# A change to a kernel

A Trainium2 kernel in Tile for eight cores. Each change is traced through the code before it is run; then its result is given, and at the end why.

## The inputs

From the reference program:

~~~python
D_MODEL = 1024
BATCH = 1
SEQ = 512
DEPTH = 1
CHUNK = 64
HEAD_DIM = 64
HA_Q = 8
HA_KV = 2
HA_GROUP = HA_Q // HA_KV
WINDOW = 128
WIN_CHUNKS = WINDOW // CHUNK
HB = 8
B_PAST_CHUNKS = 8
B_BAND = (B_PAST_CHUNKS + 1) * CHUNK
REL_CLIP = 256
T5_BUCKETS = 32
T5_MAX_DIST = 128
N_GROUPS = 4
EXPERTS_PER_GROUP = 8
EXPERT_FF = 256
TOP_K = 2
EPS = 1e-6
NEG = -1e30
N_BRANCH = 2
A_Q = HA_Q * HEAD_DIM
A_KV = HA_KV * HEAD_DIM
B_W = HB * HEAD_DIM
IN_COLS = A_Q + 2 * A_KV + 3 * B_W
SPLITS = (A_Q, A_Q + A_KV, A_Q + 2 * A_KV, A_Q + 2 * A_KV + B_W, A_Q + 2 * A_KV + 2 * B_W)
kernel_name = "hybrid_chunk_causal_swa_sink_relpos_hier_moe"
_drawn_inputs = setup_float32
def setup_float32(seed: int = 0) -> dict:
    key = jax.random.key(0)
    ks = jax.random.split(key, 24)
    f32 = jnp.float32
    nrm = lambda k, shape, scale: jax.random.normal(k, shape, f32) * scale
    L, D = DEPTH, D_MODEL
    return {
        "x": nrm(ks[0], (BATCH, SEQ, D), 1.0),
        "t5_table": nrm(ks[1], (T5_BUCKETS, HA_Q), 0.5),
        "mix_norm_g": 1.0 + nrm(ks[2], (L, D), 0.05),
        "w_in": nrm(ks[3], (L, D, IN_COLS), D ** -0.5),
        "attn_sinks": nrm(ks[4], (L, HA_Q), 0.5),
        "relpos_table": nrm(ks[5], (L, 2 * REL_CLIP + 1, HB), 0.5),
        "w_branch_a": nrm(ks[6], (L, A_Q, D), A_Q ** -0.5),
        "w_branch_b": nrm(ks[7], (L, B_W, D), B_W ** -0.5),
        "w_gate": nrm(ks[8], (L, D, N_BRANCH * D), D ** -0.5),
        "b_gate": nrm(ks[9], (L, N_BRANCH * D), 0.1),
        "w_out": nrm(ks[10], (L, D, D), D ** -0.5),
        "ffn_norm_g": 1.0 + nrm(ks[11], (L, D), 0.05),
        "w_router_group": nrm(ks[12], (L, D, N_GROUPS), D ** -0.5),
        "b_router_group": nrm(ks[13], (L, N_GROUPS), 0.01),
        "w_router_expert": nrm(ks[14], (L, D, N_GROUPS * EXPERTS_PER_GROUP), D ** -0.5),
        "b_router_expert": nrm(ks[15], (L, N_GROUPS * EXPERTS_PER_GROUP), 0.01),
        "w_expert_gate": nrm(ks[16], (L, N_GROUPS, EXPERTS_PER_GROUP, D, EXPERT_FF), D ** -0.5),
        "w_expert_up": nrm(ks[17], (L, N_GROUPS, EXPERTS_PER_GROUP, D, EXPERT_FF), D ** -0.5),
        "w_expert_down": nrm(ks[18], (L, N_GROUPS, EXPERTS_PER_GROUP, EXPERT_FF, D), EXPERT_FF ** -0.5),
        "final_norm_g": 1.0 + nrm(ks[19], (D,), 0.05),
    }
def setup_float32(seed=0):
    import zlib
    import numpy as np
    out = dict(_drawn_inputs(seed))
    spreads = {}
    factors = {'attn_sinks': 8.0, 'b_gate': 2.931, 'b_router_group': 10.859, 'b_router_expert': 3.198}
    for name, (base, spread) in spreads.items():
        noise = np.random.default_rng([zlib.crc32(name.encode()), seed]).standard_normal(out[name].shape)
        drawn = base * np.exp(spread * noise) if base else spread * noise
        out[name] = __import__('jax').numpy.asarray(drawn.astype(out[name].dtype))
    for name, factor in factors.items():
        out[name] = (out[name] * factor).astype(out[name].dtype)
    return out
def setup_inputs():
    return {k: jnp.asarray(v).astype(jnp.bfloat16) for k, v in setup_float32(0).items()}
~~~

## The kernel

This version passes the check below. Parts that the changes do not touch are left out, as marked.

~~~python
import numpy as np
import ml_dtypes
from concourse import bass, mybir
from concourse.libnrt import PhysicalAddress, logical_to_physical_core_id
from concourse.replica_groups import get_dma_mask_from_physical
BF = mybir.dt.bfloat16
F32 = mybir.dt.float32
I32 = mybir.dt.int32
G = [list(range(8))]
A8 = ("core_a", "core_b", "hbm")
ACT = mybir.ActivationFunctionType
ALU = mybir.AluOpType
AX = mybir.AxisListType
NEG = -1e30
EPS = 1e-6
CAP = 64
BIG = 2.0 ** 60
def input_shard_spec():
    return {
        "t5_table": (None, A8),
        "attn_sinks": (None, A8),
        "relpos_table": (None, None, A8),
        "w_gate": (None, None, A8),
        "b_gate": (None, A8),
    }
def t5_bucket(rel):
    n, ret = abs(rel), 16 if rel > 0 else 0
    return ret + (n if n < 8 else 8 + sum(n >= e for e in (12, 16, 23, 32, 46, 64, 91)))
def host_consts():
    hot = np.zeros((32, 384))
    for j in range(384):
        hot[t5_bucket(127 - j), j] = 1.0
    ident = np.eye(128)
    return [a.astype(ml_dtypes.bfloat16) for a in (np.concatenate([ident, ident[::-1]], axis=1), hot)]
def kernel(tc, ins, outs):
    nc = tc.nc
    out = outs[0]
    x = ins["x"]
    E = mybir.EngineType
    Sync, NoSync = mybir.DependencyClass.Sync, mybir.DependencyClass.NoSync
    with tc.sbuf_pool(name="sb", bufs=1) as pool, tc.psum_pool(name="ps", bufs=1) as pp:
        def sb(name, shape, dt=BF, tag=None, bufs=1):
            return pool.tile(list(shape), dt, name=name, tag=tag or name, bufs=bufs)
        def bank(name="m"):
            return pp.tile([128, 512], F32, name="m_" + name, tag="m", bufs=5)
        def obank(name):
            return pp.tile([128, 512], F32, name="o_" + name, tag="o", bufs=1)
        def tbank(name="t"):
            return pp.tile([128, 1024], BF, name="t_" + name, tag="t", bufs=2)
        def after(d, trig, why, cls=Sync):
            tc.add_manual_dep(d.ins, trig.ins.name, mybir.DependencyInfo(cls, mybir.DependencyReason.DATA), reason=why)
# ... lines 52 to 55 left out
        OG = [sb("OG%d" % i, [128, 8, 256]) for i in range(2)]
        shared = [gAll[:], oAll[:], Hall[0][:], mall[:], wall[:], Hall[1][:]] + [r[:] for r in recv] + [o[:] for o in OG] + [fall[:]]
        with tc.manual_schedule(engines={E.SP, E.PE, E.Activation, E.DVE, E.Pool}), \
# ... lines 59 to 61 left out
            def send(i, dst, src, **kw):
                inc[i] = cc.remote_dma_broadcast_einops(dst, src, remote_sem=sem[i], **kw)
                return cc.last_trigger
            def receive(i):
                cc.wait_inc(sem[i], inc[i], acquire=[shared[i]])
            def exchange(i, dst, src, **kw):
                t = send(i, dst, src, **kw)
                receive(i)
                return t
            c1, chot = host_consts()
            c1d, hotd = nc.inline_tensor(c1, name="kc1"), nc.inline_tensor(chot, name="khot")
            tiny = sb("tiny", [128, 2], F32)
            nc.vector.memset(tiny[:], 0.0)
            nc.scalar.activation(tiny[:, 1:2], tiny[:, 0:1], ACT.Exp)
            hot, t5, cI = sb("hot", [32, 384]), sb("t5", [32, 1]), sb("cI", [128, 256])
            nc.scalar.dma_start(out=hot[:], in_=hotd[:, :])
            nc.scalar.dma_start(out=t5[:], in_=ins["t5_table"][:, :])
            nc.scalar.dma_start(out=cI[:], in_=c1d[:, :])
            ident, flip = cI[:, 0:128], cI[:, 128:256]
            tab = ins["relpos_table"]
            ext = tc.dram_tile([768], BF, name="ext")
            nc.scalar.dma_start(out=ext[0:513], in_=tab[0, :, 0])
            xs = sb("xs", [128, 4, 1024], tag="big0")
            xv = x[0].rearrange("(t p) d -> p t d", p=128)
            for t in range(4):
                nc.sync.dma_start(out=xs[:, t, :], in_=xv[:, t, :])
            pid = nc.sync.partition_id()
            wq = sb("wq", [128, 8, 6, 64])
            w_in = ins["w_in"][0].rearrange("(k p) n -> p k n", p=128)
            r64 = pid * 64
            g64 = (pid // 4) * 64
            offs = (r64, r64 + 768, g64 + 512, r64 + 1280, g64 + 640, r64 + 1792)
            for i in (2, 3, 0, 1, 4, 5):
                off = offs[i]
                nc.sync.dma_start(out=wq[:, :, i, :], in_=w_in[:, :, bass.ds(off, 64)])
            wg = sb("wg", [128, 8, 256])
            smr = sb("smr", [18, 128])
            nc.gpsimd.dma_start(out=smr[0:8, :], in_=ins["mix_norm_g"][0].rearrange("(k p) -> k p", p=128))
            nc.gpsimd.dma_start(out=smr[16:18, :], in_=ins["b_gate"][0].rearrange("(k p) -> k p", p=128))
            nc.gpsimd.dma_start(out=smr[8:16, :], in_=ins["ffn_norm_g"][0].rearrange("(k p) -> k p", p=128))
            nc.gpsimd.dma_start(out=ext[513:768].unsqueeze(1), in_=tab[0, 512:513, :].broadcast_to([255, 1]))
            sinkr, row0 = sb("sinkr", [128, 1]), sb("row0", [128, 128])
            nc.gpsimd.memset(sinkr[:], 0.0)
            nc.gpsimd.dma_start(out=sinkr[0:1, :], in_=ins["attn_sinks"][:, :])
            nc.gpsimd.memset(row0[:], 0.0)
            nc.gpsimd.memset(row0[0:1, :], 1.0)
            mhalf = sb("mhalf", [128, 1], F32)
            nc.gpsimd.memset(mhalf[:], -0.5)
            warm = sb("warm", [128, 512])
            nc.vector.memset(warm[:], 0.0)
            def heat(n):
                wps = obank("warm")
                for _ in range(n):
                    nc.tensor.matmul(wps[:], lhsT=warm[:, 0:128], rhs=warm[:], start=True, stop=True)
            ss, rr = sb("ss", [128, 4], F32), sb("rr", [128, 4], F32)
            hn = sb("hn", [128, 4, 1024], tag="big1")
            hT = sb("hT", [128, 8, 512], tag="big2")
            junk, junkv = sb("junk", [128, 1024]), sb("junkv", [128, 1024], tag="gt", bufs=2)
            gT = sb("gT", [128, 18], F32)
            def square(t):
                if t:
                    nc.scalar.activation(junk[:], xs[:, t, :], ACT.Square, scale=1.0 / 32, accum_out=ss[:, t:t + 1])
                else:
                    nc.vector.scalar_tensor_tensor(junkv[:], xs[:, t, :], 1.0 / 1024, xs[:, t, :], op0=ALU.mult, op1=ALU.mult,
                                                   accum_out=ss[:, t:t + 1])
            def rstd(t):
                nc.gpsimd.tensor_scalar(rr[:, t:t + 1], ss[:, t:t + 1], EPS, None, op0=ALU.add)
                nc.gpsimd.tensor_tensor(rr[:, t:t + 1], rr[:, t:t + 1], mhalf[:], op=ALU.pow)
            heat(7)
            vps = bank("va")
            nc.tensor.matmul(vps[0:1, 0:384], lhsT=t5[:], rhs=hot[:], start=True, stop=True)
            square(0)
            rstd(0)
            va = sb("va", [1, 384])
            nc.vector.tensor_copy(va[:], vps[0:1, 0:384])
            vext = tc.dram_tile([384], BF, name="vext")
            nc.gpsimd.dma_start(out=vext[:].unsqueeze(0), in_=va[:])
            square(1)
            rstd(1)
            square(2)
            rstd(2)
            heat(2)
            smp = tbank("sm")
            nc.tensor.transpose(smp[:, 0:18], smr[:], ident[0:18, 0:18])
            nc.vector.tensor_copy(gT[:], smp[:, 0:18])
            square(3)
            rstd(3)
            TB, TA = sb("TB", [128, 512]), sb("TA", [128, 256])
            eap, vap = ext[:], vext[:]
            nc.sync.dma_start(out=TB[:], in_=bass.AP(tensor=eap.tensor, offset=eap.offset + 129, ap=[[1, 128], [1, 512]]))
            nc.sync.dma_start(out=TA[:], in_=bass.AP(tensor=vap.tensor, offset=vap.offset, ap=[[1, 128], [1, 256]]))
            nc.sync.dma_start(out=wg[:], in_=ins["w_gate"][0].rearrange("(k p) n -> p k n", p=128))
            hbg = sb("hbg", [128, 2], F32)
            nc.gpsimd.tensor_scalar(hbg[:], gT[:, 16:18], 0.5, None, op0=ALU.mult)
            nc.gpsimd.memset(TB[0:64, 0:64], NEG)
            nc.gpsimd.memset(TA[0:64, 0:64], NEG)
            nc.gpsimd.memset(TA[64:128, 128:256], NEG)
            nc.gpsimd.memset(TA[0:64, 192:256], NEG)
            identF, pair0 = sb("identF", [128, 128], F32), sb("pair", [128, 2, 64], F32)
            nc.gpsimd.tensor_copy(identF[:], ident)
            nc.gpsimd.tensor_tensor(pair0[:, 0], ident[:, 0:64], ident[:, 64:128], op=ALU.add)
            nc.gpsimd.tensor_scalar(pair0[:, 1], pair0[:, 0], 1.0 / 1024, None, op0=ALU.mult)
            nc.gpsimd.tensor_copy(pair0[:, 0], pair0[:, 1])
            quad, e256 = sb("quad", [128, 4, 32], F32), sb("e256", [128, 1], F32)
            for q in range(4):
                nc.gpsimd.tensor_tensor(quad[:, q], pair0[:, 0, 0:32], pair0[:, 0, 32:64], op=ALU.add)
            nc.gpsimd.memset(e256[:], EPS * 256)
            quad = quad[:].rearrange("p a b -> p (a b)")
            pair, identF = pair0[:].rearrange("p a b -> p (a b)"), identF[:]
            ones, tri, dup = sb("ones", [64, 128]), sb("tri", [64, 2, 64]), sb("dup", [64, 2, 64])
            iota = sb("iota", [128, 64, 4])
            nc.gpsimd.memset(ones[:], 1.0)
            for i in range(2):
                nc.gpsimd.affine_select(out=tri[:, i, :], in_=ones[:, 0:64], pattern=[[1, 64]], compare_op=ALU.is_ge, fill=0.0,
                                        base=0, channel_multiplier=-1)
                nc.gpsimd.tensor_scalar(dup[:, i, :], ident[0:64, 0:64], 1024.0, None, op0=ALU.mult)
            nc.gpsimd.iota(iota[:], pattern=[[1, 64], [0, 4]], base=1, channel_multiplier=0, allow_small_or_imprecise_dtypes=True)
            tri, dup, ones = tri[:].rearrange("p a b -> p (a b)"), dup[:].rearrange("p a b -> p (a b)"), ones[:]
            wab = sb("wab", [128, 8, 1024])
            d = nc.sync.dma_start(out=wab[0:64], in_=ins["w_branch_a"][0].rearrange("(r p) n -> p r n", p=64))
            nc.sync.dma_start(out=wab[64:128], in_=ins["w_branch_b"][0].rearrange("(r p) n -> p r n", p=64))
            wo = sb("wo", [128, 8, 1024])
            wov = ins["w_out"][0].rearrange("(k p) n -> p k n", p=128)
            xres, gg = sb("xres", [128, 512]), sb("gg", [128, 256])
            wre, wrg, rb = sb("wre", [128, 8, 32]), sb("wrg", [128, 8, 4]), sb("rb", [64, 36])
            for h in range(2):
                hs = slice(h * 64, h * 64 + 64)
                c = slice(h * 512, h * 512 + 512)
                nc.sync.dma_start(out=xres[hs, :], in_=x[0, bass.ds(pid * 64, 64), c])
            nc.sync.dma_start(out=wrg[:], in_=ins["w_router_group"][0].rearrange("(p k) n -> p k n", k=8))
            nc.sync.dma_start(out=wre[:], in_=ins["w_router_expert"][0].rearrange("(p k) n -> p k n", k=8))
            nc.sync.dma_start(out=rb[:, 0:4], in_=ins["b_router_group"][:, :].broadcast_to([64, 4]))
            nc.sync.dma_start(out=rb[:, 4:36], in_=ins["b_router_expert"][:, :].broadcast_to([64, 32]))
            nc.sync.dma_start(out=wo[:, 0:4], in_=wov[:, 0:4])
            wge, wue, wde = sb("wge", [128, 8, 4, 256]), sb("wue", [128, 8, 4, 256]), sb("wde", [128, 2, 4, 1024])
            def wload(name, e):
                dst = {"w_expert_gate": wge, "w_expert_up": wue, "w_expert_down": wde}[name]
                src = ins[name][0].rearrange("g e (k p) n -> (g e) p k n", p=128)
                return nc.sync.dma_start(out=dst[:, :, e, :], in_=src[bass.ds(pid * 4 + e, 1)].squeeze(0))
            wload("w_expert_gate", 0)
            nc.sync.dma_start(out=wo[:, 4:6], in_=wov[:, 4:6])
            for q in range(4):
                nc.sync.dma_start(out=gg[q * 32:q * 32 + 32, :],
                                  in_=ins["final_norm_g"][q * 256:q * 256 + 256].unsqueeze(0).broadcast_to([32, 256]))
            wr = sb("wr", [128, 8, 36])
            nc.gpsimd.tensor_scalar(wr[:, :, 0:4], wrg[:], BIG, None, op0=ALU.mult)
            nc.gpsimd.tensor_scalar(rb[:, 0:4], rb[:, 0:4], BIG, None, op0=ALU.mult)
            nc.gpsimd.tensor_copy(wr[:, :, 4:36], wre[:])
            gap = gT[:, 0:8].unsqueeze(2).broadcast_to([128, 8, 128])
            tps = {}
            def norm_a(t):
                nc.vector.tensor_scalar(hn[:, t, :], xs[:, t, :], rr[:, t:t + 1], None, op0=ALU.mult)
                ta = pp.tile([128, 1024], BF, name="xa", tag="m", bufs=5)
                tb = pp.tile([128, 1024], BF, name="xb", tag="m", bufs=5)
                tps[t] = (ta, tb)
                for k in range(8):
                    o = ta[:, k * 128:(k + 1) * 128] if k < 3 else tb[:, (k - 3) * 128:(k - 2) * 128]
                    nc.tensor.transpose(o, hn[:, t, k * 128:(k + 1) * 128], ident)
            def norm_b(t):
                cols = slice(t * 128, t * 128 + 128)
                ta, tb = tps[t]
                for k in range(3):
                    nc.scalar.activation(hT[:, k, cols], ta[:, k * 128:(k + 1) * 128], ACT.Copy, scale=gT[:, k:k + 1])
                nc.vector.tensor_tensor(hT[:, 3:, cols], tb[:, 0:640].rearrange("p (k n) -> p k n", n=128), gap[:, 3:, :], op=ALU.mult)
            qT, kT, vv = sb("qT", [128, 512]), sb("kT", [128, 512]), sb("vv", [128, 4, 128])
            pk = {}
            def kproj(t):
                if t % 2 == 0:
                    pk[0] = bank("k")
                o = pk[0][:, (t % 2) * 128:(t % 2) * 128 + 128]
                for k in range(8):
                    nc.tensor.matmul(o, lhsT=wq[:, k, 2:4, :], rhs=hT[:, k, t * 128:t * 128 + 128], start=k == 0, stop=k == 7)
                if t % 2:
                    nc.scalar.activation(kT[:, (t - 1) * 128:(t + 1) * 128], pk[0][:, 0:256], ACT.Copy)
            def qproj(t0, n):
                p = bank("q")
                cols = slice(t0 * 128, (t0 + n) * 128)
                for k in range(8):
                    nc.tensor.matmul(p[:, 0:n * 128], lhsT=wq[:, k, 0:2, :], rhs=hT[:, k, cols], start=k == 0, stop=k == 7)
                nc.scalar.activation(qT[:, cols], p[:, 0:n * 128], ACT.Copy, scale=0.125)
            def vproj(t0, n):
                p = pp.tile([128, 512], F32, name="v", tag="t", bufs=2)
                for t in range(t0, t0 + n):
                    o = p[:, (t - t0) * 128:(t - t0 + 1) * 128]
                    for k in range(8):
                        nc.tensor.matmul(o, lhsT=hT[:, k, t * 128:t * 128 + 128], rhs=wq[:, k, 4:6, :], start=k == 0, stop=k == 7)
                nc.vector.tensor_copy(vv[:, t0:t0 + n, :].rearrange("p a d -> p (a d)"), p[:, 0:n * 128])
            oT = sb("oT", [128, 512])
            nm, den, rec = sb("nm", [128, 4, 2], F32), sb("den", [128, 4, 2], F32), sb("rec", [128, 4, 2], F32)
            st = {}
            def scores(t):
                nb, na, t0 = (t + 1) * 128, (256 if t else 128), max(t - 1, 0)
                cols = slice(t * 128, t * 128 + 128)
                sA, sB = bank("sA"), bank("sB")
                nc.tensor.matmul(sA[:, 0:na], lhsT=qT[0:64, cols], rhs=kT[0:64, t0 * 128:nb], start=True, stop=False)
                nc.tensor.matmul(sB[:, 0:nb], lhsT=qT[64:128, cols], rhs=kT[64:128, 0:nb], start=True, stop=False)
                if t:
                    nc.tensor.matmul(sA[:, 0:128], lhsT=TA[:, 128:256], rhs=flip, start=False, stop=False)
                nc.tensor.matmul(sA[:, na - 128:na], lhsT=TA[:, 0:128], rhs=flip, start=False, stop=True)
                nc.tensor.matmul(sA[:, na:na + 1], lhsT=row0[:], rhs=sinkr[:], start=True, stop=True)
                for j in range(t + 1):
                    dl = (t - j) * 128
                    nc.tensor.matmul(sB[:, j * 128:(j + 1) * 128], lhsT=TB[:, dl:dl + 128], rhs=flip, start=False, stop=j == t)
                st[t] = (sA, sB, na, nb, t0)
            def rowmax(t):
                sA, sB, na, nb, t0 = st[t]
                nc.vector.tensor_reduce(nm[:, t, 0:1], sA[:, 0:na + 1], axis=AX.X, op=ALU.max, negate=True)
                nc.vector.tensor_reduce(nm[:, t, 1:2], sB[:, 0:nb], axis=AX.X, op=ALU.max, negate=True)
            def expo(t):
                sA, sB, na, nb, t0 = st[t]
                PA = pool.tile([128, 258], BF, name="PA", tag="PA", bufs=4)
                PB = pool.tile([128, 512], BF, name="PB", tag="PB", bufs=4)
                nc.scalar.activation(PA[:, 0:na + 1], sA[:, 0:na + 1], ACT.Exp, bias=nm[:, t, 0:1], accum_out=den[:, t, 0:1])
                nc.scalar.activation(PB[:, 0:nb], sB[:, 0:nb], ACT.Exp, bias=nm[:, t, 1:2], accum_out=den[:, t, 1:2])
                st[t] = st[t] + (PA, PB)
            def probs_t(t):
                sA, sB, na, nb, t0, PA, PB = st[t]
                n = (na + nb) // 128
                tp = tbank("P")
                for j in range(n):
                    src = PA[:, j * 128:(j + 1) * 128] if j * 128 < na else PB[:, j * 128 - na:(j + 1) * 128 - na]
                    nc.tensor.transpose(tp[:, j * 128:(j + 1) * 128], src, ident)
                PT = pool.tile([128, 768], BF, name="PT", tag="PT", bufs=3)
                nc.vector.tensor_copy(PT[:, 0:n * 128], tp[:, 0:n * 128])
                nc.vector.reciprocal(rec[:, t, :], den[:, t, :])
                st[t] = st[t] + (PT,)
            Ob = {}
            def pv(t):
                sA, sB, na, nb, t0, PA, PB, PT = st[t]
                if not Ob:
                    Ob[0] = obank("O")
                O = Ob[0][:, t * 128:t * 128 + 128]
                for j in range(na // 128):
                    nc.tensor.matmul(O[:, 0:64], lhsT=PT[:, j * 128:(j + 1) * 128], rhs=vv[:, t0 + j, 0:64],
                                     start=j == 0, stop=j == na // 128 - 1)
                for j in range(t + 1):
                    nc.tensor.matmul(O[:, 64:128], lhsT=PT[:, na + j * 128:na + (j + 1) * 128], rhs=vv[:, j, 64:128],
                                     start=j == 0, stop=j == t)
                osb = pool.tile([128, 128], BF, name="osb", tag="osb", bufs=4)
                nc.vector.tensor_tensor(osb[:].rearrange("p (a d) -> p a d", a=2), O.rearrange("p (a d) -> p a d", a=2),
                                        rec[:, t, :].unsqueeze(2).broadcast_to([128, 2, 64]), op=ALU.mult)
                st[t] = st[t] + (osb,)
            def o_t(ts):
                tp = tbank("o")
                for t in ts:
                    nc.tensor.transpose(tp[:, t * 128:t * 128 + 128], st[t][-1][:], ident)
                cols = slice(min(ts) * 128, max(ts) * 128 + 128)
                return nc.scalar.activation(oT[:, cols], tp[:, cols], ACT.Copy)
            gate = sb("gate", [128, 2, 512])
            gps = {}
            def gmm(b, ks):
                if b not in gps:
                    gps[b] = bank("g")
                for k in ks:
                    nc.tensor.matmul(gps[b][:], lhsT=wg[:, k, b * 128:(b + 1) * 128], rhs=hT[:, k, :], start=k == 0, stop=k == 7)
            def gact(b):
                gt = pool.tile([128, 512], BF, name="gt", tag="gt", bufs=2)
                nc.scalar.activation(gt[:], gps[b][:], ACT.Tanh, bias=hbg[:, b:b + 1], scale=0.5)
                return nc.vector.tensor_scalar(gate[:, b, :], gt[:], 0.5, 0.5, op0=ALU.mult, op1=ALU.add)
            norm_a(0)
            heat(2)
            norm_a(1)
            norm_b(0)
            heat(1)
            kproj(0)
            norm_a(2)
            norm_b(1)
            kproj(1)
            norm_a(3)
            norm_b(2)
            kproj(2)
            norm_b(3)
            kproj(3)
            qproj(3, 1)
            vproj(3, 1)
            scores(3)
            rowmax(3)
            qproj(2, 1)
            expo(3)
            vproj(2, 1)
            scores(2)
            rowmax(2)
            qproj(0, 2)
            expo(2)
            probs_t(3)
            scores(1)
            scores(0)
# ... lines 349 to 370 left out
            exchange(0, gAll[:].rearrange("p (R b) f -> p R b f", R=8), gate[:].rearrange("p b (S f) -> p b S f", S=8),
                     rearrange="R p b S f -> S p R b f")
            d = nc.sync.dma_start(out=wo[:, 6:8], in_=wov[:, 6:8])
            after(d, last_o, "with E1")
            d = wload("w_expert_up", 0)
# ... lines 376 to 379 left out
            WT, wrf = sb("WT", [36, 128, 8]), sb("wrf", [128, 8, 36], F32)
            wtp = tbank("wt")
            for k in range(8):
                nc.tensor.transpose(wtp[0:36, k * 128:(k + 1) * 128], wr[:, k, :], ident)
            nc.vector.tensor_copy(WT[:].rearrange("n p k -> n k p"), wtp[0:36, :].rearrange("n (k p) -> n k p", k=8))
            def router_weights():
                wtf = WT[:].rearrange("n p k -> n (p k)")
                wtq = tbank("wq")
                for k in range(8):
                    nc.tensor.transpose(wtq[:, k * 36:(k + 1) * 36], wtf[:, k * 128:(k + 1) * 128], ident[0:36, 0:36])
                nc.vector.tensor_tensor(wrf[:], wtq[:, 0:288].rearrange("p (k n) -> p k n", k=8),
                                        gT[:, 8:16].unsqueeze(2).broadcast_to([128, 8, 36]), op=ALU.mult)
            heat(1)
            ys = sb("ys", [128, 2, 512])
            mA, mB, mg = sb("mA", [128, 512]), sb("mB", [128, 512]), sb("mg", [128, 512])
            gf = gAll[:].rearrange("p a f -> p (a f)")
            for q in range(2):
                ya, yb = bank("ya"), bank("yb")
                for i in range(4):
                    nbk = q * 4 + i
                    for r in range(8):
                        for lo, y in ((0, ya), (64, yb)):
                            nc.tensor.matmul(y[:, i * 64:(i + 1) * 64], lhsT=wab[lo:lo + 64, r, nbk * 128:(nbk + 1) * 128],
                                             rhs=oAll[lo:lo + 64, r, :], start=r == 0, stop=r == 7)
                c = slice(q * 256, q * 256 + 256)
                nc.scalar.activation(ys[:, 0, c], ya[:, 0:256], ACT.Copy)
                nc.scalar.activation(ys[:, 1, c], yb[:, 0:256], ACT.Copy)
                if q == 0:
                    router_weights()
            for q in range(2):
                c = slice(q * 256, q * 256 + 256)
                nc.vector.tensor_tensor(mA[:, c], ys[:, 0, c], gf[:, c], op=ALU.mult)
                nc.vector.tensor_tensor(mB[:, c], ys[:, 1, c], gf[:, 512 + q * 256:512 + q * 256 + 256], op=ALU.mult)
                nc.vector.tensor_tensor(mg[:, c], mA[:, c], mB[:, c], op=ALU.add)
            xp = bank("xp")
            for k in range(8):
                for h in range(2):
                    nc.tensor.matmul(xp[h * 64:h * 64 + 64, :], lhsT=mg[:, k * 64:(k + 1) * 64], rhs=wo[:, k, h * 512:(h + 1) * 512],
                                     start=k == 0, stop=k == 7)
            heat(2)
            x2 = sb("x2", [128, 512], F32)
            for q in range(2):
                c = slice(q * 256, q * 256 + 256)
                nc.vector.tensor_tensor(x2[:, c], xp[:, c], xres[:, c], op=ALU.add)
            for i in range(2):
# ... lines 425 to 428 left out
            for q in range(2):
                c = slice(q * 256, q * 256 + 256)
                xt_ps = bank("x2T")
                for j in range(2):
                    nc.tensor.transpose(xt_ps[:, j * 128:(j + 1) * 128], x2[:, (q * 2 + j) * 128:(q * 2 + j + 1) * 128], identF)
                nc.scalar.activation(junk[:, c], x2[:, c], ACT.Square, accum_out=sq[:, q:q + 1])
                nc.vector.tensor_copy(x2T[:, q * 2:q * 2 + 2, :].rearrange("p a f -> p (a f)"), xt_ps[:, 0:256])
            lgp, r2p = bank("lg"), bank("r2")
            r2, ms2 = sb("r2", [128, 1], F32), sb("ms2", [128, 1], F32)
            def lgmm(j, first, last):
                for h in range(2):
                    nc.tensor.matmul(lgp[0:64, 0:36], lhsT=x2T[:, j, h * 64:h * 64 + 64], rhs=wrf[:, h * 4 + j, :],
                                     start=first and h == 0, stop=last and h == 1)
# ... lines 442 to 448 left out
            hb = sb("hb", [128, 512])
            nc.scalar.activation(hb[:, 0:256], x2[:, 0:256], ACT.Copy, scale=r2[:])
            exchange(2, Hall[0][:], hb[:, 0:256], repeat="R p f -> S p R f")
            nc.scalar.activation(hb[:, 256:512], x2[:, 256:512], ACT.Copy, scale=r2[:])
            H = slice(0, 64)
            lg = sb("lg", [64, 36], F32)
            nc.vector.scalar_tensor_tensor(lg[:], lgp[H, 0:36], r2[H], rb[:], op0=ALU.mult, op1=ALU.add)
            ngm = sb("ngm", [64, 2], F32)
            nc.vector.tensor_reduce(ngm[:, 0:1], lg[:, 0:4], axis=AX.X, op=ALU.max, negate=True)
            em = sb("em", [64, 32], F32)
            nc.vector.scalar_tensor_tensor(em[:].rearrange("p (g e) -> p g e", g=4), lg[:, 0:4].unsqueeze(2).broadcast_to([64, 4, 8]),
                                           ngm[:, 0:1], lg[:, 4:36].rearrange("p (g e) -> p g e", g=4), op0=ALU.add, op1=ALU.add)
            v8 = sb("v8", [64, 8], F32)
            nc.vector.max(v8[:], em[:])
            mmine, wmine = sb("mmine", [64, 32]), sb("wmine", [64, 32])
            mm = nc.vector.tensor_scalar(mmine[:], em[:], v8[:, 1:2], None, op0=ALU.is_ge)
            exchange(3, mall[:], mmine[:].rearrange("p (S e) -> p S e", S=8), rearrange="R p S e -> S p R e")
            exchange(5, Hall[1][:], hb[:, 256:512], repeat="R p f -> S p R f")
# ... lines 467 to 471 left out
            nv1 = sb("nv1", [64, 1], F32)
            nc.vector.tensor_scalar(nv1[:], v8[:, 0:1], -1.0, None, op0=ALU.mult)
            ge, zg = sb("ge", [64, 4], F32), sb("zg", [64, 1], F32)
            nc.vector.tensor_scalar(ngm[:, 1:2], ngm[:, 0:1], 1.0 / BIG, None, op0=ALU.mult)
            nc.scalar.activation(ge[:], lg[:, 0:4], ACT.Exp, bias=ngm[:, 1:2], scale=1.0 / BIG, accum_out=zg[:])
            ex = sb("ex", [64, 32], F32)
            nc.scalar.activation(ex[:], em[:], ACT.Exp, bias=nv1[:])
            wx, s2 = sb("wx", [64, 32], F32), sb("s2", [64, 1], F32)
            nc.vector.scalar_tensor_tensor(wx[:], em[:], v8[:, 1:2], ex[:], op0=ALU.is_ge, op1=ALU.mult, accum_out=s2[:])
            zz = sb("zz", [64, 1], F32)
            nc.vector.tensor_tensor(zz[:], s2[:], zg[:], op=ALU.mult)
            nc.vector.reciprocal(zz[:], zz[:])
            nc.vector.tensor_scalar(wmine[:], wx[:], zz[:], 0.5, op0=ALU.mult, op1=ALU.mult)
            exchange(4, wall[:], wmine[:].rearrange("p (S e) -> p S e", S=8), rearrange="R p S e -> S p R e")
            heat(9)
# ... lines 487 to 500 left out
            XT = sb("XT", [128, 8, 4, 64], tag="big0")
# ... lines 502 to 523 left out
            def sel_t():
                tpS = tbank("S")
                for pr in range(2):
                    for r in range(8):
                        c0 = (pr * 8 + r) * 64
                        for e2 in range(2):
                            nc.tensor.transpose(tpS[e2 * 64:e2 * 64 + 64, c0:c0 + 64], SelW[:, r, :, pr * 2 + e2], ident[0:64, 0:64])
                nc.scalar.activation(SelT[:].rearrange("p a r f -> p (a r f)"), tpS[:], ACT.Copy)
            hsl = sb("hsl", [128, 4, 2, 64])
            for e in range(4):
# ... lines 534 to 541 left out
                th = pool.tile([128, 128], F32, name="th", tag="th", bufs=2)
                nc.scalar.activation(th[:], pgu[:, 0:128], ACT.Tanh, scale=0.5)
                sg = pool.tile([128, 128], F32, name="sg", tag="sg", bufs=2)
                nc.vector.scalar_tensor_tensor(sg[:], th[:], 1.0, pgu[:, 0:128], op0=ALU.add, op1=ALU.mult)
                nc.vector.tensor_tensor(hsl[:, e].rearrange("p f c -> p (f c)"), sg[:], pgu[:, 128:256], op=ALU.mult)
            Y = sb("Y", [128, 2, 2, 512], tag="big2")
            def down(pr, pc):
                yp = bank("y") if pr else pp.tile([128, 512], F32, name="y", tag="t", bufs=2)
# ... lines 550 to 562 left out
            def comb(cp, u, s, pr):
                for i in range(2):
                    for c4 in range(4):
                        nc.tensor.matmul(cp[c4 * 32:c4 * 32 + 32, i * 256:i * 256 + 256], lhsT=SelT[:, pr, s + i, u * 32:u * 32 + 32],
                                         rhs=Y[:, pr, c4 // 2, (c4 % 2) * 256:(c4 % 2) * 256 + 256], start=pr == 0 and i == 0,
                                         stop=pr == 1 and i == 1, tile_position=(0, c4 * 32))
# ... lines 569 to 593 left out
            with tc.If(fv > 0):
# ... lines 595 to 605 left out
                with tc.For_i(0, 32) as e:
# ... lines 607 to 615 left out
                    th = pool.tile([128, 128], F32, name="th", tag="th", bufs=2)
                    nc.scalar.activation(th[:], pgu[:, 0:128], ACT.Tanh, scale=0.5)
                    sg = pool.tile([128, 128], F32, name="sg", tag="sg", bufs=2)
                    nc.vector.scalar_tensor_tensor(sg[:], th[:], 1.0, pgu[:, 0:128], op0=ALU.add, op1=ALU.mult)
                    nc.vector.tensor_tensor(hsl[:, 0].rearrange("p f c -> p (f c)"), sg[:], pgu[:, 128:256], op=ALU.mult)
                    yp = pp.tile([128, 512], F32, name="y", tag="t", bufs=2)
# ... lines 622 to 660 left out
~~~

## The check

Each version is built for the chip and then run in the instruction-level simulator with its race detector on. The run must end, and the outputs must be finite and agree with the reference within bounds. A version can fail by a data race, a semaphore race, a deadlock, NaN or inf, wrong values, a read of memory that it has not written, or a refusal by the build. The simulator fills memory that was never written with NaN and refuses most reads of bytes that still belong to an earlier tile. Tile gives a tile its slot at its first write; tiles of one tag take their slots in the order in which the code first writes them, while other ready work may be reordered; a deadlock over slots is found when the kernel is built.

## Change 1, to the kernel above

~~~diff
--- before.py
+++ after.py
@@ -74,16 +74,19 @@
             nc.vector.memset(tiny[:], 0.0)
             nc.scalar.activation(tiny[:, 1:2], tiny[:, 0:1], ACT.Exp)
             hot, t5, cI = sb("hot", [32, 384]), sb("t5", [32, 1]), sb("cI", [128, 256])
+            smr, smr2 = sb("smr", [8, 128]), sb("smr2", [10, 128])
             nc.scalar.dma_start(out=hot[:], in_=hotd[:, :])
             nc.scalar.dma_start(out=t5[:], in_=ins["t5_table"][:, :])
-            nc.scalar.dma_start(out=cI[:], in_=c1d[:, :])
-            ident, flip = cI[:, 0:128], cI[:, 128:256]
             tab = ins["relpos_table"]
             ext = tc.dram_tile([768], BF, name="ext")
             nc.scalar.dma_start(out=ext[0:513], in_=tab[0, :, 0])
             xs = sb("xs", [128, 4, 1024], tag="big0")
             xv = x[0].rearrange("(t p) d -> p t d", p=128)
-            for t in range(4):
+            nc.sync.dma_start(out=xs[:, 0, :], in_=xv[:, 0, :])
+            nc.sync.dma_start(out=cI[:], in_=c1d[:, :])
+            nc.sync.dma_start(out=smr[:], in_=ins["mix_norm_g"][0].rearrange("(k p) -> k p", p=128))
+            ident, flip = cI[:, 0:128], cI[:, 128:256]
+            for t in range(1, 4):
                 nc.sync.dma_start(out=xs[:, t, :], in_=xv[:, t, :])
             pid = nc.sync.partition_id()
             wq = sb("wq", [128, 8, 6, 64])
@@ -91,18 +94,14 @@
             r64 = pid * 64
             g64 = (pid // 4) * 64
             offs = (r64, r64 + 768, g64 + 512, r64 + 1280, g64 + 640, r64 + 1792)
-            for i in (2, 3, 0, 1, 4, 5):
-                off = offs[i]
-                nc.sync.dma_start(out=wq[:, :, i, :], in_=w_in[:, :, bass.ds(off, 64)])
+            def wqload(i):
+                nc.sync.dma_start(out=wq[:, :, i, :], in_=w_in[:, :, bass.ds(offs[i], 64)])
+            for i in (2, 3, 0, 1):
+                wqload(i)
             wg = sb("wg", [128, 8, 256])
-            smr = sb("smr", [18, 128])
-            nc.gpsimd.dma_start(out=smr[0:8, :], in_=ins["mix_norm_g"][0].rearrange("(k p) -> k p", p=128))
-            nc.gpsimd.dma_start(out=smr[16:18, :], in_=ins["b_gate"][0].rearrange("(k p) -> k p", p=128))
-            nc.gpsimd.dma_start(out=smr[8:16, :], in_=ins["ffn_norm_g"][0].rearrange("(k p) -> k p", p=128))
             nc.gpsimd.dma_start(out=ext[513:768].unsqueeze(1), in_=tab[0, 512:513, :].broadcast_to([255, 1]))
             sinkr, row0 = sb("sinkr", [128, 1]), sb("row0", [128, 128])
             nc.gpsimd.memset(sinkr[:], 0.0)
-            nc.gpsimd.dma_start(out=sinkr[0:1, :], in_=ins["attn_sinks"][:, :])
             nc.gpsimd.memset(row0[:], 0.0)
             nc.gpsimd.memset(row0[0:1, :], 1.0)
             mhalf = sb("mhalf", [128, 1], F32)
@@ -114,45 +113,71 @@
                 for _ in range(n):
                     nc.tensor.matmul(wps[:], lhsT=warm[:, 0:128], rhs=warm[:], start=True, stop=True)
             ss, rr = sb("ss", [128, 4], F32), sb("rr", [128, 4], F32)
-            hn = sb("hn", [128, 4, 1024], tag="big1")
             hT = sb("hT", [128, 8, 512], tag="big2")
-            junk, junkv = sb("junk", [128, 1024]), sb("junkv", [128, 1024], tag="gt", bufs=2)
+            junk = sb("junk", [128, 1024])
             gT = sb("gT", [128, 18], F32)
             def square(t):
-                if t:
-                    nc.scalar.activation(junk[:], xs[:, t, :], ACT.Square, scale=1.0 / 32, accum_out=ss[:, t:t + 1])
-                else:
-                    nc.vector.scalar_tensor_tensor(junkv[:], xs[:, t, :], 1.0 / 1024, xs[:, t, :], op0=ALU.mult, op1=ALU.mult,
-                                                   accum_out=ss[:, t:t + 1])
+                nc.scalar.activation(junk[:], xs[:, t, :], ACT.Square, scale=1.0 / 32, accum_out=ss[:, t:t + 1])
             def rstd(t):
                 nc.gpsimd.tensor_scalar(rr[:, t:t + 1], ss[:, t:t + 1], EPS, None, op0=ALU.add)
                 nc.gpsimd.tensor_tensor(rr[:, t:t + 1], rr[:, t:t + 1], mhalf[:], op=ALU.pow)
-            heat(7)
+                nc.gpsimd.tensor_copy(rh[:, 0, t:t + 1], rr[:, t:t + 1])
+                nc.gpsimd.tensor_tensor(rh[:, 1, t:t + 1], rr[:, t:t + 1], rh[:, 0, t:t + 1], op=ALU.subtract)
+            rh = sb("rh", [128, 2, 4])
+            heat(5)
+            smp = tbank("sm")
+            nc.tensor.transpose(smp[:, 0:8], smr[:], ident[0:8, 0:8])
+            nc.vector.tensor_copy(gT[:, 0:8], smp[:, 0:8])
+            gap = gT[:, 0:8].unsqueeze(2).broadcast_to([128, 8, 128])
+            tps = {}
+            def norm_a(t):
+                na = 2 if t < 2 else 0
+                tb = pp.tile([128, 1024], BF, name="xb", tag="m", bufs=5)
+                ta = pp.tile([128, 1024], BF, name="xa", tag="m", bufs=5) if na else None
+                tps[t] = (ta, tb, na)
+                for k in range(8):
+                    o = ta[:, k * 128:(k + 1) * 128] if k < na else tb[:, (k - na) * 128:(k - na + 1) * 128]
+                    nc.tensor.transpose(o, xs[:, t, k * 128:(k + 1) * 128], ident)
+            def norm_b(t):
+                cols = slice(t * 128, t * 128 + 128)
+                ta, tb, na = tps[t]
+                for k in range(na):
+                    nc.scalar.activation(hT[:, k, cols], ta[:, k * 128:(k + 1) * 128], ACT.Copy, scale=gT[:, k:k + 1])
+                nc.vector.tensor_tensor(hT[:, na:, cols], tb[:, 0:(8 - na) * 128].rearrange("p (k n) -> p k n", n=128), gap[:, na:, :], op=ALU.mult)
+            square(0)
+            rstd(0)
+            norm_a(0)
+            norm_b(0)
             vps = bank("va")
             nc.tensor.matmul(vps[0:1, 0:384], lhsT=t5[:], rhs=hot[:], start=True, stop=True)
-            square(0)
-            rstd(0)
+            norm_a(1)
+            square(1)
+            norm_b(1)
             va = sb("va", [1, 384])
             nc.vector.tensor_copy(va[:], vps[0:1, 0:384])
             vext = tc.dram_tile([384], BF, name="vext")
             nc.gpsimd.dma_start(out=vext[:].unsqueeze(0), in_=va[:])
-            square(1)
             rstd(1)
+            norm_a(2)
             square(2)
+            norm_b(2)
             rstd(2)
             heat(2)
-            smp = tbank("sm")
-            nc.tensor.transpose(smp[:, 0:18], smr[:], ident[0:18, 0:18])
-            nc.vector.tensor_copy(gT[:], smp[:, 0:18])
+            norm_a(3)
             square(3)
+            norm_b(3)
             rstd(3)
+            nc.gpsimd.dma_start(out=smr2[8:10, :], in_=ins["b_gate"][0].rearrange("(k p) -> k p", p=128))
+            nc.gpsimd.dma_start(out=smr2[0:8, :], in_=ins["ffn_norm_g"][0].rearrange("(k p) -> k p", p=128))
+            nc.gpsimd.dma_start(out=sinkr[0:1, :], in_=ins["attn_sinks"][:, :])
             TB, TA = sb("TB", [128, 512]), sb("TA", [128, 256])
             eap, vap = ext[:], vext[:]
             nc.sync.dma_start(out=TB[:], in_=bass.AP(tensor=eap.tensor, offset=eap.offset + 129, ap=[[1, 128], [1, 512]]))
+            wqload(4)
             nc.sync.dma_start(out=TA[:], in_=bass.AP(tensor=vap.tensor, offset=vap.offset, ap=[[1, 128], [1, 256]]))
+            wqload(5)
             nc.sync.dma_start(out=wg[:], in_=ins["w_gate"][0].rearrange("(k p) n -> p k n", p=128))
             hbg = sb("hbg", [128, 2], F32)
-            nc.gpsimd.tensor_scalar(hbg[:], gT[:, 16:18], 0.5, None, op0=ALU.mult)
             nc.gpsimd.memset(TB[0:64, 0:64], NEG)
             nc.gpsimd.memset(TA[0:64, 0:64], NEG)
             nc.gpsimd.memset(TA[64:128, 128:256], NEG)
@@ -207,45 +232,44 @@
             nc.gpsimd.tensor_scalar(wr[:, :, 0:4], wrg[:], BIG, None, op0=ALU.mult)
             nc.gpsimd.tensor_scalar(rb[:, 0:4], rb[:, 0:4], BIG, None, op0=ALU.mult)
             nc.gpsimd.tensor_copy(wr[:, :, 4:36], wre[:])
-            gap = gT[:, 0:8].unsqueeze(2).broadcast_to([128, 8, 128])
-            tps = {}
-            def norm_a(t):
-                nc.vector.tensor_scalar(hn[:, t, :], xs[:, t, :], rr[:, t:t + 1], None, op0=ALU.mult)
-                ta = pp.tile([128, 1024], BF, name="xa", tag="m", bufs=5)
-                tb = pp.tile([128, 1024], BF, name="xb", tag="m", bufs=5)
-                tps[t] = (ta, tb)
-                for k in range(8):
-                    o = ta[:, k * 128:(k + 1) * 128] if k < 3 else tb[:, (k - 3) * 128:(k - 2) * 128]
-                    nc.tensor.transpose(o, hn[:, t, k * 128:(k + 1) * 128], ident)
-            def norm_b(t):
-                cols = slice(t * 128, t * 128 + 128)
-                ta, tb = tps[t]
-                for k in range(3):
-                    nc.scalar.activation(hT[:, k, cols], ta[:, k * 128:(k + 1) * 128], ACT.Copy, scale=gT[:, k:k + 1])
-                nc.vector.tensor_tensor(hT[:, 3:, cols], tb[:, 0:640].rearrange("p (k n) -> p k n", n=128), gap[:, 3:, :], op=ALU.mult)
+            Rs = sb("Rs", [128, 512], F32)
+            def spread():
+                p = bank("R")
+                for t in range(4):
+                    for i in range(2):
+                        nc.tensor.matmul(p[:, t * 128:t * 128 + 128], lhsT=rh[:, i, t:t + 1].broadcast_to([128, 128]), rhs=ident,
+                                         start=i == 0, stop=i == 1)
+                nc.scalar.activation(Rs[:], p[:], ACT.Copy)
+            def small_t():
+                p = tbank("sm2")
+                nc.tensor.transpose(p[:, 0:10], smr2[:], ident[0:10, 0:10])
+                nc.vector.tensor_copy(gT[:, 8:18], p[:, 0:10])
+                nc.gpsimd.tensor_scalar(hbg[:], gT[:, 16:18], 0.5, None, op0=ALU.mult)
             qT, kT, vv = sb("qT", [128, 512]), sb("kT", [128, 512]), sb("vv", [128, 4, 128])
             pk = {}
             def kproj(t):
                 if t % 2 == 0:
-                    pk[0] = bank("k")
-                o = pk[0][:, (t % 2) * 128:(t % 2) * 128 + 128]
+                    pk[t] = bank("k")
+                o = pk[t - t % 2][:, (t % 2) * 128:(t % 2) * 128 + 128]
                 for k in range(8):
                     nc.tensor.matmul(o, lhsT=wq[:, k, 2:4, :], rhs=hT[:, k, t * 128:t * 128 + 128], start=k == 0, stop=k == 7)
-                if t % 2:
-                    nc.scalar.activation(kT[:, (t - 1) * 128:(t + 1) * 128], pk[0][:, 0:256], ACT.Copy)
+            def kout(t):
+                c = slice(t * 128, t * 128 + 256)
+                nc.vector.tensor_tensor(kT[:, c], pk[t][:, 0:256], Rs[:, c], op=ALU.mult)
             def qproj(t0, n):
                 p = bank("q")
                 cols = slice(t0 * 128, (t0 + n) * 128)
                 for k in range(8):
                     nc.tensor.matmul(p[:, 0:n * 128], lhsT=wq[:, k, 0:2, :], rhs=hT[:, k, cols], start=k == 0, stop=k == 7)
-                nc.scalar.activation(qT[:, cols], p[:, 0:n * 128], ACT.Copy, scale=0.125)
+                nc.vector.scalar_tensor_tensor(qT[:, cols], p[:, 0:n * 128], 0.125, Rs[:, cols], op0=ALU.mult, op1=ALU.mult)
             def vproj(t0, n):
                 p = pp.tile([128, 512], F32, name="v", tag="t", bufs=2)
                 for t in range(t0, t0 + n):
                     o = p[:, (t - t0) * 128:(t - t0 + 1) * 128]
                     for k in range(8):
                         nc.tensor.matmul(o, lhsT=hT[:, k, t * 128:t * 128 + 128], rhs=wq[:, k, 4:6, :], start=k == 0, stop=k == 7)
-                nc.vector.tensor_copy(vv[:, t0:t0 + n, :].rearrange("p a d -> p (a d)"), p[:, 0:n * 128])
+                for t in range(t0, t0 + n):
+                    nc.scalar.activation(vv[:, t, :], p[:, (t - t0) * 128:(t - t0 + 1) * 128], ACT.Copy, scale=rr[:, t:t + 1])
             oT = sb("oT", [128, 512])
             nm, den, rec = sb("nm", [128, 4, 2], F32), sb("den", [128, 4, 2], F32), sb("rec", [128, 4, 2], F32)
             st = {}
@@ -316,23 +340,19 @@
                     nc.tensor.matmul(gps[b][:], lhsT=wg[:, k, b * 128:(b + 1) * 128], rhs=hT[:, k, :], start=k == 0, stop=k == 7)
             def gact(b):
                 gt = pool.tile([128, 512], BF, name="gt", tag="gt", bufs=2)
-                nc.scalar.activation(gt[:], gps[b][:], ACT.Tanh, bias=hbg[:, b:b + 1], scale=0.5)
+                gr = pool.tile([128, 512], F32, name="gr", tag="gr", bufs=1)
+                nc.vector.tensor_tensor(gr[:], gps[b][:], Rs[:], op=ALU.mult)
+                nc.scalar.activation(gt[:], gr[:], ACT.Tanh, bias=hbg[:, b:b + 1], scale=0.5)
                 return nc.vector.tensor_scalar(gate[:, b, :], gt[:], 0.5, 0.5, op0=ALU.mult, op1=ALU.add)
-            norm_a(0)
-            heat(2)
-            norm_a(1)
-            norm_b(0)
-            heat(1)
             kproj(0)
-            norm_a(2)
-            norm_b(1)
             kproj(1)
-            norm_a(3)
-            norm_b(2)
             kproj(2)
-            norm_b(3)
             kproj(3)
+            spread()
             qproj(3, 1)
+            kout(0)
+            kout(2)
+            small_t()
             vproj(3, 1)
             scores(3)
             rowmax(3)
~~~

### Trace

1. The diff, hunk by hunk.
   - Hunk 1: adds `smr` [8,128] and `smr2` [10,128]. The `cI` load and the mix-norm load move to the sync queue behind `xs` tile 0.
   - Hunk 2: `wqload` runs for i = 2, 3, 0, 1. The three `smr` DMAs and the `sinkr` DMA leave this place.
   - Hunk 3: `hn` (tag big1) and `junkv` (tag gt) go. All squares run on ScalarE, and `rh` [128,2,4] BF is added. `norm_a`/`norm_b` transpose raw `xs` into tag-m banks. `smr2`, `sinkr` and wq 4 and 5 load later.
   - Hunk 4: `Rs`, `spread` (an m bank), `small_t` (a t bank) and `kout` appear. `pk` is keyed by the even t. The r factor moves to the q, k and v evacuations.
   - Hunk 5: `gr` F32 is added in `gact`. The projections are followed by `spread`, `kout` and `small_t`.

2. Are names defined before use? `rstd` names `rh`, which is created after the `def` but before `rstd(0)`. `gap`, `tps`, `norm_a` and `norm_b` precede `norm_a(0)`, and `ident` is set right after the `cI` DMA. `heat(5)` reads only `warm`, memset earlier. No visible line still reads `hn` or `junkv`.

3. Are all bytes of `gT` written before they are read? `smp[:, 0:8]` comes from `smr[:]`, 8 rows filled by mix_norm_g, and `gT[:, 0:8]` is copied before `norm_b(0)`. In `small_t`, `smr2` rows 0..7 hold ffn_norm_g and rows 8..9 hold b_gate, whose 256 local values give 2×128. The ten columns go to `gT[:, 8:18]`, so 8:16 is the ffn gain and 16:18 the gate bias. `hbg` reads 16:18 after that copy, and `router_weights` reads 8:16 much later. Layout and order both match.

4. Transpose indices, by hand.
   - t = 0: na = 2. k = 0, 1 go to `ta` columns 0..255; k = 2..7 go to `tb` columns 0..767. `norm_b` has ScalarE write hT 0, 1 and VectorE take `tb[:, 0:768]` as 6×128 into `hT[:, 2:]`.
   - t = 1 is the same.
   - t = 2, 3: na = 0. `ta` is None and never indexed, because `k < 0` is false. `tb` columns 0..1023 are 2048 B, exactly one bank, and `hT[:, 0:]` takes 8×128.
   
   Input and output are both BF with even, aligned runs. The Trainium skill's PSUM page says such a transpose lands each element at its own address. VectorE has one PSUM input, and `gap` is in SBUF.

5. Is the algebra still the norm? hT now holds x·g without r. r belongs to the token, which is a column of hT and therefore a column of the q, k and gate outputs, but a partition of v. `kout` multiplies by `Rs[:, c]`; `qproj` multiplies by 0.125 and `Rs[:, cols]`; `vproj` uses `scale=rr[:, t:t + 1]` with tokens on partitions. `gact` multiplies by the whole `Rs` before the 0.5 scale, and `hbg` already carries 0.5·b. Every visible consumer of hT gets r exactly once.

6. Does `spread` produce r along columns? The stationary operand is `rh[:, i, t]` repeated over 128 columns and the moving operand is the identity. out[m, n] = Σ_p rh[p]·I[p, n] = rh[n], the same on all partitions m. At i = 0 it writes the BF high part, and i = 1 adds the BF remainder of rr, so the sum is far finer than one BF rounding. For t = 0 columns are 0..127, for t = 3 they are 384..511. Each start at the next t clears bits over the whole bank but not data, and the earlier group is already closed. The step-0 column operand is a read; for Fast Weight Load the TensorE page allows column steps from -1,023 to 1,024 elements, which includes 0. Values hold.

7. `kproj` groups: t = 0 creates `pk[0]`, t = 1 uses `pk[1 - 1]`, t = 2 creates `pk[2]`, t = 3 uses `pk[2]` at columns 128..255. `kout(0)` writes kT 0..255 and `kout(2)` writes 256..511. Both precede `scores(3)`, which reads kT 0..511. With a single key the delayed read would have lost a bank; two keys prevent that.

8. Can the five m slots deadlock? First writes in code order are: xa0 and xb0, va, xa1 and xb1, xb2, xb3, k0, k2, R, q3, sA3, sB3.
   - Through xb1 there are five tiles. xb2 needs one freed; `norm_b(0)` frees two without later PE work.
   - xb3 takes the other. k0 and k2 reuse banks released by `norm_b(1)` or the `va` copy, and R needs one more of those or of `norm_b(2)`.
   - q3 comes after `norm_b(3)`. Live then are k0, k2, R, q3, four of five.
   - sA3 takes the fifth. sB3 needs a release, and R is freed by the ScalarE copy, q3 by the VectorE product, k0 and k2 by `kout`, all earlier in the code.
   
   No release sits behind the instruction that needs it.

9. Can the two t slots deadlock? sm is released by the copy into `gT[:, 0:8]`. sm2 then fits, and its VectorE copy waits only for its transpose. v3 takes the other slot and is read by ScalarE. The order is satisfiable.

10. Can a queue cycle form through `small_t`? PE waits for the `smr2` DMAs, issued from GpSimd after `rstd(3)`, whose input is `square(3)` on ScalarE. None of those wait on PE's `small_t`. The GpSimd `hbg` multiply now follows the `wr` work, which needs `wrg`, `wre` and `rb` from the sync queue. That queue's earlier TA load needs `vext`, written from GpSimd before `rstd(1)` on data from an early PE matmul. Nothing visible there needs the gate, so the chain is acyclic.

11. Late loads. wq slots 4 and 5 are first read by `vproj(3, 1)`, printed after both `wqload` calls. `sinkr` is memset first, its row 0 DMA follows, and `scores(3)` is the first reader. Tile orders each overlapping pair.

12. Operand rules for new instructions: GpSimd compute touches only `rr`, `rh`, `ss`, `mhalf`, `gT` and `hbg`, all SBUF. `kout`, the q product and `gr` take one PSUM input and one SBUF input, starting at partition 0. The ScalarE evacuations read PSUM and write SBUF. `gr` has one slot: the second product waits for the first Tanh, which comes earlier in the code and waits on nothing after it.

13. Space: `Rs` adds 2048 B, `gr` 2048 B, and `smr2` and `rh` a few hundred. The gt tag's visible maximum falls from 2048 to 1024 B in two slots, giving 2048 B back; `hn` may give back more. Growth is small even if big1 survives.

14. Lines 349 to 370 hold the remaining gate and attention calls and are unseen; partly left out: `down`.

15. Weighing: no printed line yields a stale read, a cycle or an unscaled value. The riskiest new access is the repeated-column stationary operand in `spread`, feeding `Rs` for q, k and the gate. It is closed by `start=i == 0, stop=i == 1` with rhs `ident`, and by `rstd(3)` being printed before it. The lesser risk is the delayed read of the k banks, closed by `pk[t - t % 2]`. The forecast is a pass.

Verdict before the run: it passes the check (chance of passing: 84 in 100).

### Result

The version passed the check.

## Why change 1 passed

A near version read memory that it had not written, or went out of bounds:

~~~text
concourse.bass_interp.WorkerFailure: Worker process crashed during simulation: 1 (exit code 1), 2 (exit code 1), 3 (exit code 1), 4 (exit code 1), 5 (exit code 1), 6 (exit code 1), 7 (exit code 1), 8 (exit code 1)
Worker 1 raised RuntimeError: Attempt to read data for sbuf tensor gT_159 (id: 34) accessed memory that's uninitialized
(The other workers' errors are in this exception's `raised`, and on stderr.)
~~~

From that version to this one:

~~~diff
--- before.py
+++ after.py
@@ -188,5 +188,4 @@
             nc.gpsimd.tensor_scalar(pair0[:, 1], pair0[:, 0], 1.0 / 1024, None, op0=ALU.mult)
             nc.gpsimd.tensor_copy(pair0[:, 0], pair0[:, 1])
-            nc.gpsimd.tensor_scalar(hbg[:], gT[:, 16:18], 0.5, None, op0=ALU.mult)
             quad, e256 = sb("quad", [128, 4, 32], F32), sb("e256", [128, 1], F32)
             for q in range(4):
@@ -246,4 +245,5 @@
                 nc.tensor.transpose(p[:, 0:10], smr2[:], ident[0:10, 0:10])
                 nc.vector.tensor_copy(gT[:, 8:18], p[:, 0:10])
+                nc.gpsimd.tensor_scalar(hbg[:], gT[:, 16:18], 0.5, None, op0=ALU.mult)
             qT, kT, vv = sb("qT", [128, 512]), sb("kT", [128, 512]), sb("vv", [128, 4, 128])
             pk = {}
~~~

The easiest place to break was the split of `gT`. In the kernel before the change one copy, `nc.vector.tensor_copy(gT[:], smp[:, 0:18])`, filled all 18 columns early. Now `nc.vector.tensor_copy(gT[:, 0:8], smp[:, 0:8])` fills only eight there. Columns 8 to 17 are first written inside `small_t` by `nc.vector.tensor_copy(gT[:, 8:18], p[:, 0:10])`, and `small_t()` is called only after `kout(2)`.

The near version had `nc.gpsimd.tensor_scalar(hbg[:], gT[:, 16:18], 0.5, None, op0=ALU.mult)` beside the `pair0` setup, ahead of that call in program order. No earlier write of columns 16 and 17 existed for Tile to order it behind, so it read unwritten bytes. The message names tensor `gT_159` and uninitialized memory. It gives neither columns nor instruction, but the differing lines are this one multiply, removed there and added in `small_t`. In the passing version it directly follows the copy, so a read-after-write dependency covers it.

Reads of 0:8 follow the early copy, and the printed read of `gT[:, 8:16]` in `router_weights` comes after `small_t()`. The deciding rule, a read such as this multiply's needs an earlier write in the traced code, is inferred from the message together with the differing lines. The other consumers of hT each apply r once, through `Rs` or `rr`.

The trace in hindsight. Step 3 decided it: it followed all 18 columns, 8 from `smr` and 8 + 2 from `smr2`, and placed the `hbg` read "after that copy", which is exactly what the near version lacked. Step 15 ranked the repeated-column operand in `spread` as riskiest and did not name the split of `gT` there, though step 3 had closed it. The pass settles, for build and simulator, that the step-0 column operand is accepted, that the five m slots and two t slots do not deadlock, and that the space fits. Steps 5 and 14 rested partly on unseen gate and attention calls; the pass covers those too. Behaviour on a chip: not run.

To carry over. When one load-and-copy that fills a small tile is split into an early and a late part, list each column range's readers and check that every one is traced after the copy that writes its own range, helper reads such as a bias scaling included.
